# A change to a kernel

A Trainium2 kernel in raw Bass. Each change is traced through the code before it is run; then its result is given, and at the end why.

## The inputs

From the reference program:

~~~python
D_MODEL = 1024
BATCH = 1
SEQ = 512
DEPTH = 2
EPS = 1e-6
RWKV_HEADS = 8
RWKV_HEAD_DIM = 64
RWKV_DIM = RWKV_HEADS * RWKV_HEAD_DIM
DECAY_LORA = 64
AAA_LORA = 64
GATE_LORA = 160
RWKV_IN = 3 * RWKV_DIM + DECAY_LORA + AAA_LORA + GATE_LORA
GN_EPS = 64e-5
MLA_HEADS = 4
MLA_NOPE = 64
MLA_ROPE = 32
MLA_QK = MLA_NOPE + MLA_ROPE
MLA_V = 64
MLA_DIM = MLA_HEADS * MLA_V
Q_LORA = 192
KV_LORA = 128
MLA_IN = Q_LORA + KV_LORA + MLA_ROPE
ROPE_THETA = 10000.0
Q_BLOCK = 128
GMLP_GROUPS = 4
GMLP_GROUP_DIM = 64
GMLP_DIM = GMLP_GROUPS * GMLP_GROUP_DIM
CHUNK = 128
GMLP_IN = 2 * GMLP_DIM
N_IN = RWKV_IN + MLA_IN + GMLP_IN
D_MIX = RWKV_DIM + MLA_DIM + GMLP_DIM
MEM_TOKENS = 256
MEM_HEADS = 4
MEM_HEAD_DIM = 64
MEM_DIM = MEM_HEADS * MEM_HEAD_DIM
N_GROUPS = 4
EXPERTS_PER_GROUP = 8
N_EXPERTS = N_GROUPS * EXPERTS_PER_GROUP
TOP_K = 2
D_EXPERT = 512
MOE_BLOCK = 128
kernel_name = 'hybrid_rwkv7_mla_gmlp_memxattn_hmoe'
~~~

The reference program's inputs, by name, type and shape:

~~~text
x: float32 [1, 512, 1024]
mem: float32 [1, 256, 1024]
positions: int32 [1, 512]
norm_mix_g: float32 [2, 1024]
w_in: float32 [2, 1024, 2688]
shift_mu: float32 [2, 1824]
rwkv_w0: float32 [2, 512]
rwkv_w_up: float32 [2, 64, 512]
rwkv_a0: float32 [2, 512]
rwkv_a_up: float32 [2, 64, 512]
rwkv_g_up: float32 [2, 160, 512]
rwkv_k_k: float32 [2, 512]
rwkv_k_a: float32 [2, 512]
rwkv_r_k: float32 [2, 8, 64]
rwkv_ln_g: float32 [2, 512]
rwkv_ln_b: float32 [2, 512]
mla_q_norm_g: float32 [2, 192]
mla_w_uq: float32 [2, 192, 384]
mla_kv_norm_g: float32 [2, 128]
mla_w_ukv: float32 [2, 128, 512]
mla_q_g: float32 [2, 96]
mla_k_g: float32 [2, 96]
gmlp_v_norm_g: float32 [2, 256]
gmlp_ws: float32 [2, 4, 128, 128]
gmlp_b: float32 [2, 4, 128]
w_out: float32 [2, 1024, 1024]
mem_norm_g: float32 [1024]
mem_w_kv: float32 [1024, 512]
mem_k_g: float32 [64]
norm_mem_g: float32 [2, 1024]
mem_w_q: float32 [2, 1024, 256]
mem_q_g: float32 [2, 64]
mem_w_o: float32 [2, 256, 1024]
norm_ffn_g: float32 [2, 1024]
moe_w_group: float32 [2, 1024, 4]
moe_b_group: float32 [2, 4]
moe_w_expert: float32 [2, 1024, 32]
moe_b_expert: float32 [2, 32]
moe_w1: float32 [2, 32, 1024, 512]
moe_w3: float32 [2, 32, 1024, 512]
moe_w2: float32 [2, 32, 512, 1024]
~~~

## The kernel

This version passes the check below. Parts that the changes do not touch are left out, as marked.

~~~python
import numpy as np
import concourse.bass as bass
from concourse import mybir
from contextlib import ExitStack
F32 = mybir.dt.float32
I32 = mybir.dt.int32
ALU = mybir.AluOpType
ACT = mybir.ActivationFunctionType
AX = mybir.AxisListType.X
P = 128
DEPTH, SEQ, D = 2, 512, 1024
NT = SEQ // P
KD = D // P
# ... lines 14 to 18 left out
NG, NE, EPG = 4, 32, 8
DE = 512
HM = DE // P
CAP = 64
# ... lines 23 to 42 left out
class Chain:
    def __init__(self, sem):
        self.sem, self.n = sem, 0
    def on(self, eng):
        def step(ins):
            self.n += 1
            ins.then_inc(self.sem, 1)
            eng.wait_ge(self.sem, self.n)
        return step
def build(nc, xT_d, memT_d, pos_d, inv_d, colp_d, memcol_d, w_in_d, lora_d, gup_d, gup2_d, wuq_d, wukv_d, wsT_d,
          gb_d, w_out_d, wkv_d, wm_d, wr_d, br_d, we_d, out_d):
    ctx = ExitStack()
    with ctx:
# ... lines 56 to 60 left out
        def sem(name):
            stage.append(held[0].enter_context(nc.semaphore(name)))
            return stage[-1]
# ... lines 64 to 81 left out
        B = [ctx.enter_context(nc.psum_tensor(f"bank{i}", [P, 512], F32)) for i in range(8)]
        xT = sb("xT", [P, KD, SEQ])
        hT = sb("hT", [P, KD, SEQ])
        ring = sb("ring", [P, 6, 4096])
        arena = sb("arena", [P, 10880])
        ident = sb("ident", [P, P])
# ... lines 88 to 91 left out
        before = sb("before", [P, P])
# ... lines 93 to 96 left out
        scan_keep = sb("scan_keep", [P, SEQ])
        slot_iota = sb("slot_iota", [P, SEQ])
        slot0 = sb("slot0", [P, NE])
# ... lines 100 to 107 left out
        wr = sb("wr", [P, KD, NG + NE])
        brb = sb("brb", [P, NG + NE])
# ... lines 110 to 115 left out
        small = sb("small", [P, 640])
# ... lines 117 to 147 left out
        vch, ach, gch = Chain(s_vc), Chain(s_ac), Chain(s_gp)
# ... lines 149 to 152 left out
        with nc.Block() as block:
            @block.sync
            def _(eng):
# ... lines 156 to 160 left out
                eng.dma_start(small[:, 0:HALF], inv_d).then_inc(s_in, 16)
# ... lines 162 to 244 left out
            def _(eng):
# ... lines 246 to 254 left out
                eng.activation(small[:, 256:512], B[0][:, 0:MEM], ACT.Sqrt, bias=epsc[:, 0:1]).then_inc(s_mrt, 1)
# ... lines 256 to 259 left out
                for i in range(2):
                    eng.wait_ge(s_mkv, 3 + i)
                    eng.activation(memV[:, i, :], B[2 + i][:, 0:MEM], ACT.Copy).then_inc(s_mev, 1)
# ... lines 263 to 294 left out
        s_vc, s_ac, s_gp = layer_sem("dve_order_l"), layer_sem("act_order_l"), layer_sem("pool_order_l")
        vch, ach, gch = Chain(s_vc), Chain(s_ac), Chain(s_gp)
        s_par = layer_sem("params_loaded")
        s_sq, s_sqd = layer_sem("squares"), layer_sem("squares_summed")
        s_rt, s_h = layer_sem("norm_root"), layer_sem("h_ready")
# ... lines 300 to 303 left out
        s_e = [layer_sem(f"expert_weights{u}") for u in range(6)]
        with nc.Fori(0, DEPTH) as layer:
# ... lines 306 to 337 left out
            def norm_scale(eng, n0, gain):
# ... lines 339 to 341 left out
                for k in range(KD):
                    eng.scalar_tensor_tensor(out=hT[:, k, :], in0=xT[:, k, :], scalar=col(gain, k), in1=B[4][:, :],
                                             op0=ALU.mult, op1=ALU.mult).then_inc(s_h, 1)
# ... lines 345 to 390 left out
            with nc.Block() as block:
                @block.sync
                def _(eng):
# ... lines 394 to 403 left out
                    eng.dma_start(wr[:, :, :], wr_d[lay].rearrange("a p k n -> p (a k) n")).then_inc(s_par, 16)
                    eng.dma_start(brb[:, :], br_d[lay].broadcast_to([P, NG + NE])).then_inc(s_par, 16)
# ... lines 406 to 411 left out
                def _(eng):
                    a = ach.on(eng)
                    def evict(n):
# ... lines 415 to 417 left out
                        if shifted:
# ... lines 419 to 421 left out
                            eng.activation(shp[:, m % 2, 1:SEQ + 1], B[n % 4][:, :], ACT.Copy).then_inc(s_pad, 1)
                        else:
                            eng.activation(dest[j][0:w, :], B[n % 4][0:w, :], ACT.Copy).then_inc(s_pad, 1)
# ... lines 425 to 466 left out
                    for i in range(NT):
                        eng.wait_ge(s_pj, NTILE + i + 1)
                        eng.activation(gv[:, i, :], B[(NTILE + i) % 4][:, 0:256], ACT.Copy)
                        eng.activation(kr[:, i, :], B[(NTILE + i) % 4][:, 256:288], ACT.Copy).then_inc(s_pad, 1)
# ... lines 471 to 553 left out
                def _(eng):
# ... lines 555 to 589 left out
                    for n, j in enumerate(TILE_ORDER):
# ... lines 591 to 594 left out
                        for k in range(KD):
                            if n == 0:
                                eng.wait_ge(s_h, k + 1)
# ... lines 598 to 639 left out
            with nc.Block() as block:
                @block.tensor
                def _(eng):
# ... lines 643 to 656 left out
                    for n0 in (0, 2):
# ... lines 658 to 692 left out
                        for L in range(6):
                            m = level_rows(L)
                            for q in range(4):
                                if L:
                                    eng.wait_ge(s_xa, levels + 4 * (L - 1) + q + 1)
                                if L == 5:
                                    for h in range(4):
                                        last = nc.tensor.transpose(B[4 + q][:, h * P:(h + 1) * P],
                                                                   quarter(XU, q)[:, h, :], ident[:, :])
# ... lines 702 to 766 left out
                def _(eng):
                    for n0 in (0, 2):
                        if n0:
                            eng.wait_ge(s_y, n0)
                        for i in range(3 * n0, 3 * n0 + 6):
                            dst = (Vt, Bt, Kt)[i % 3][(i // 3) % 2]
                            eng.wait_ge(s_tr, i + 1)
                            eng.activation(dst, B[i % 2][:, :], ACT.Copy).then_inc(s_tc, 1)
                        for q in range(4):
                            eng.wait_ge(s_xt, 4 * n0 + q + 1)
                            eng.activation(quarter(XU, q), four(B[4 + (q + 2) % 4][:, :]),
                                           ACT.Copy).then_inc(s_xc, 1)
                        for q in range(4):
                            eng.wait_ge(s_xt, 4 * n0 + 4 + q + 1)
                            eng.activation(quarter(XL, q), four(B[4 + q][:, :]), ACT.Copy).then_inc(s_xc, 1)
                        for s in range(2):
                            eng.wait_ge(s_wb, n0 + s + 1)
                            eng.activation(flat(Wm[s]), B[s][:, :], ACT.Copy).then_inc(s_wbc, 1)
                        for s in range(2):
                            n = n0 + s
                            eng.wait_ge(s_u, n + 1)
                            eng.activation(flat(Um), B[2][:, :], ACT.Copy).then_inc(s_uc, 1)
                            if s:
                                eng.wait_ge(s_y, n)
                                eng.activation(rT[:, :, (n - 1) * P:n * P], fours(B[6][:, :]),
                                               ACT.Copy).then_inc(s_yc, 1)
                        eng.wait_ge(s_y, n0 + 2)
                        eng.activation(rT[:, :, (n0 + 1) * P:(n0 + 2) * P], fours(B[7][:, :]),
                                       ACT.Copy).then_inc(s_yc, 1)
                @block.vector
                def _(eng):
                    v = vch.on(eng)
                    k = 0
                    for n0 in (0, 2):
                        if n0:
                            eng.wait_ge(s_y, n0)
                        for s in range(2):
# ... lines 804 to 811 left out
                            v(eng.tensor_tensor(XL[s], big[s][:, :, 0, :],
                                                pair1[:, :].unsqueeze(1).to_broadcast([P, RH, P]), ALU.mult))
                            eng.tensor_tensor(XL[s], XL[s], ident[:, :].unsqueeze(1).to_broadcast([P, RH, P]),
# ... lines 815 to 819 left out
                        for L in range(6):
                            m = level_rows(L)
                            shape = [m.stop, 4, 32 >> L, 2 << L]
                            for q in range(4):
                                k += 1
                                eng.wait_ge(s_t1, k)
                                eng.tensor_tensor(odd4(quarter(T1, q)[m], L), odd4(four(B[q][m, :]), L),
                                                  lvl[m, L, :].rearrange("p (a j) -> p a j", j=2 << L)
                                                  .unsqueeze(1).to_broadcast(shape), ALU.mult).then_inc(s_tm, 1)
# ... lines 829 to 836 left out
                        for s in range(2):
# ... lines 838 to 853 left out
                            for e in range(2):
                                rows = slice(64 * e, 64 * e + 64)
                                last = eng.tensor_tensor(STb[(n + 1) % 2][rows, :, 64 * e:64 * e + 64], Stmp[rows],
                                                         fexp[rows, :, n:n + 1].to_broadcast([64, RC, RN]), ALU.mult)
                            last.then_inc(s_stc, 1)
                            if n < NT - 2:
                                v(eng.tensor_tensor(ST[:, :, :], Stmp,
                                                    fexp[:, :, n:n + 1].to_broadcast([P, RC, RN]), ALU.mult))
# ... lines 862 to 864 left out
            with nc.Block() as block:
# ... lines 866 to 885 left out
                def _(eng):
# ... lines 887 to 889 left out
                    eng.activation(small[:, 628:629], epsc[:, 0:1], ACT.Sqrt)
# ... lines 891 to 893 left out
                def _(eng):
                    v = vch.on(eng)
# ... lines 896 to 898 left out
                    for c in range(RC):
# ... lines 900 to 908 left out
                        v(eng.tensor_tensor(hT[:, c, :], X2[:, c, :], B[c][:, :], ALU.mult))
# ... lines 910 to 926 left out
            lat = small[:, 0:12]
            qk_rs = small[:, 16:48]
            g_rs = small[:, 48:64]
            mx, sm = small[:, 64:80], small[:, 80:96]
            lat_w = small[:, 100:103]
# ... lines 932 to 944 left out
            SC = float(QK) ** -0.5
            def copy_probs(eng, n):
# ... lines 947 to 950 left out
                eng.activation(PT[h % 2][:, 0:i + 1, i * P:(i + 1) * P],
                               B[2 + n % 2][:, 0:(i + 1) * P].rearrange("p (j q) -> p j q", q=P),
                               ACT.Copy).then_inc(s_pc, 1)
            def mla_out(eng, h):
                rows = slice(64 * (h % 2), 64 * (h % 2) + 64)
                eng.wait_ge(s_pv, h + 1)
                eng.activation(hT[rows, 4 + h // 2, :], B[4 + h % 2][rows, :], ACT.Copy).then_inc(s_oc, 1)
# ... lines 958 to 963 left out
            def flip_probs(eng, n):
# ... lines 965 to 967 left out
                for j in range(n % NT + 1):
                    last = nc.tensor.transpose(B[2 + n % 2][:, j * P:(j + 1) * P],
                                               Pm[n % 2][:, j * P:(j + 1) * P], ident[:, :])
                last.then_inc(s_pt, 1)
            def pv(eng, h):
# ... lines 973 to 976 left out
                for j in range(NT):
                    last = nc.tensor.matmul(B[4 + h % 2][rows, j * P:SEQ], v_sb[:, j, h * 64:(h + 1) * 64],
                                            PT[h % 2][:, j, j * P:SEQ], start=j == 0, stop=j == NT - 1)
                last.then_inc(s_pv, 1)
            with nc.Block() as block:
# ... lines 982 to 993 left out
                def _(eng):
                    g = gch.on(eng)
# ... lines 996 to 1001 left out
                    eng.tensor_tensor(wsm, wsm, mask4[:, 2:3, :].to_broadcast([P, 4, P]),
                                      ALU.mult).then_inc(s_ws, 1)
                @block.scalar
                def _(eng):
                    a = ach.on(eng)
# ... lines 1007 to 1011 left out
                    for i in range(NT):
                        eng.wait_ge(s_up, i + 1)
                        eng.wait_ge(s_l4, 1)
                        eng.activation(q_sb[:, i, :, :], B[1 + i][:, 0:384].rearrange("p (h n) -> p h n", h=HEADS),
                                       ACT.Copy, scale=lat[:, 2 * i:2 * i + 1]).then_inc(s_upc, 1)
                    for i in range(NT):
                        eng.wait_ge(s_up, 4 + i + 1)
                        src = B[(5 + i) % 8][:, :].rearrange("p (h n) -> p h n", h=HEADS)
                        eng.activation(k_sb[:, i, :, 0:NOPE], src[:, :, 0:NOPE], ACT.Copy,
                                       scale=lat[:, 2 * i + 1:2 * i + 2])
                        eng.activation(v_sb[:, i, :].rearrange("p (h n) -> p h n", h=HEADS), src[:, :, NOPE:P],
                                       ACT.Copy, scale=lat[:, 2 * i + 1:2 * i + 2]).then_inc(s_upc, 1)
# ... lines 1024 to 1027 left out
                    for z, src in enumerate((q_sb, k_sb)):
# ... lines 1029 to 1037 left out
                    for z in range(8):
                        eng.wait_ge(s_qt, z + 1)
                        dst = (qT if z < 4 else kTm)[0:QK, z % 4, :]
                        eng.activation(dst, B[z][0:QK, :], ACT.Copy,
# ... lines 1042 to 1059 left out
                def _(eng):
                    v = vch.on(eng)
                    for z, (t, c) in enumerate(((t14, 0), (cq2, 1))):
# ... lines 1063 to 1070 left out
                    cos_b = cosT[:, :, :].unsqueeze(2).to_broadcast([P, NT, HEADS, HALF])
                    sin_b = sinT[:, :, :].unsqueeze(2).to_broadcast([P, NT, HEADS, HALF])
# ... lines 1073 to 1078 left out
                    v(eng.tensor_copy(k_sb[:, :, :, NOPE:QK], kr[:, :, :].unsqueeze(2).to_broadcast(
# ... lines 1080 to 1091 left out
                    v(eng.tensor_reduce(g_rs, gsq, AX, ALU.add))
                    eng.sem_inc(s_gs, 1)
                    for z in range(2):
                        eng.wait_ge(s_r1, z + 1)
                        v(eng.tensor_reduce(qk_rs[:, 16 * z:16 * z + 16], qk_sq, AX, ALU.add))
# ... lines 1097 to 1100 left out
                    for z, t in enumerate((q_sb, k_sb)):
                        f = t.rearrange("p i h n -> p (i h) n")
                        eng.tensor_tensor(f, f, qk_rs[:, 16 * z:16 * z + 16].unsqueeze(2).to_broadcast(
                            [P, 16, QK]), ALU.mult).then_inc(s_qn, 1)
                    f = gv.rearrange("p i (g n) -> p (i g) n", n=RN)
                    eng.tensor_tensor(f, f, g_rs.unsqueeze(2).to_broadcast([P, 16, RN]), ALU.mult).then_inc(s_gn, 1)
                    n = 0
                    for h in range(HEADS):
                        for i in range(NT):
                            w = (i + 1) * P
                            eng.wait_ge(s_sc, n + 1)
                            v(eng.tensor_reduce(mx[:, n:n + 1], B[n % 2][:, 0:w], AX, ALU.max))
# ... lines 1113 to 1118 left out
                    for c in range(2):
                        eng.wait_ge(s_sp, c + 1)
                        v(eng.scalar_tensor_tensor(out=gtmp.rearrange("p (n t) -> p n t", t=P),
                                                   in0=B[6 + c][:, :].rearrange("p (n t) -> p n t", t=P),
                                                   scalar=col("gv_g", c),
                                                   in1=gbb[:, c:c + 1, :].to_broadcast([P, NT, P]),
                                                   op0=ALU.mult, op1=ALU.add))
                        v(eng.tensor_tensor(hT[:, 6 + c, :], gtmp, uT[:, c, :], ALU.mult))
                @block.tensor
                def _(eng):
# ... lines 1129 to 1149 left out
                    for z in range(8):
                        eng.wait_ge(s_qn, z // 4 + 1)
                        src = (q_sb, k_sb)[z // 4]
                        for i in range(NT):
                            last = nc.tensor.transpose(B[z][0:QK, i * P:(i + 1) * P], src[:, i, z % 4, :], ident[:, :])
# ... lines 1155 to 1167 left out
                    for h in range(HEADS):
                        for i in range(NT):
# ... lines 1170 to 1174 left out
                            nc.tensor.matmul(B[n % 2][:, w - P:w], ident[:, :], causal[:, :], start=False,
# ... lines 1176 to 1192 left out
            mxx, smx = small[:, 0:16], small[:, 16:32]
            xf = small[:, 32:48]
# ... lines 1195 to 1199 left out
            s_xf, s_xg, s_xv, s_xo = sem("x_flipped"), sem("x_flip_copied"), sem("x_pv"), sem("x_out")
            SCX = float(RN) ** -0.5
# ... lines 1202 to 1207 left out
            def expert_row(e):
                return bass.ds(layer * NE + e, 1)
# ... lines 1210 to 1212 left out
            def flip_x(eng, h):
                eng.wait_ge(s_xn, h + 1)
                if h:
                    eng.wait_ge(s_xg, 2 * h)
                for m in range(2):
                    for i in range(NT):
                        last = nc.tensor.transpose(B[4 + m][:, i * P:(i + 1) * P],
                                                   Px[h % 2][:, i, m * P:(m + 1) * P], ident[:, :])
                    last.then_inc(s_xf, 1)
            def pv_x(eng, h):
                rows = slice(64 * (h % 2), 64 * (h % 2) + 64)
                eng.wait_ge(s_xg, 2 * (h + 1))
# ... lines 1225 to 1230 left out
            def copy_x(eng, h):
                for m in range(2):
# ... lines 1233 to 1235 left out
                    eng.activation(PXT[h % 2][:, m, :], B[4 + m][:, :], ACT.Copy).then_inc(s_xg, 1)
            def out_x(eng, h):
                rows = slice(64 * (h % 2), 64 * (h % 2) + 64)
                eng.wait_ge(s_xv, h + 1)
                eng.activation(oX[rows, h // 2, :], B[6 + h % 2][rows, :], ACT.Copy).then_inc(s_xo, 1)
            def norm_x(eng, v, h):
                eng.wait_ge(s_xe, 4 * (h + 1))
                v(eng.reciprocal(smx[:, 4 * h:4 * h + 4], smx[:, 4 * h:4 * h + 4]))
                eng.tensor_tensor(Px[h % 2], Px[h % 2],
                                  smx[:, 4 * h:4 * h + 4].unsqueeze(2).to_broadcast([P, NT, MEM]),
                                  ALU.mult).then_inc(s_xn, 1)
            with nc.Block() as block:
                @block.sync
                def _(eng):
                    for j in range(3):
                        load_unit(eng, 0, j, 0, s_e[j])
                @block.tensor
                def _(eng):
                    for z in range(2):
                        eng.wait_ge(s_wo[z], 16)
                    for c in range(KD):
                        if c >= 4:
                            eng.wait_ge(s_or, c - 3)
                        for k in range(KD):
                            last = nc.tensor.matmul(B[c % 4][:, :], w_out[:, k, c * P:(c + 1) * P], hT[:, k, :],
# ... lines 1261 to 1265 left out
                    for c in range(2):
                        for k in range(KD):
                            if c == 0:
                                eng.wait_ge(s_h, KD + k + 1)
                            last = nc.tensor.matmul(B[c][:, :], wmq[:, k, c * P:(c + 1) * P], hT[:, k, :], start=k == 0,
# ... lines 1271 to 1309 left out
                def _(eng):
                    a = ach.on(eng)
# ... lines 1312 to 1337 left out
                def _(eng):
                    v = vch.on(eng)
# ... lines 1340 to 1357 left out
                    for h in range(HEADS):
                        eng.wait_ge(s_xs, h + 1)
                        for z in range(2):
                            last = eng.tensor_reduce(mxx[:, 4 * h + 2 * z:4 * h + 2 * z + 2],
                                                     B[2 * (h % 2) + z][:, :].rearrange("p (i m) -> p i m", i=2),
                                                     AX, ALU.max)
# ... lines 1364 to 1372 left out
            GE = 4
            GS = GE * CAP
            selg = [arena[:, 4096 + 1024 * z:5120 + 1024 * z].rearrange("p (i s) -> p i s", i=NT) for z in range(2)]
            xgg = [hT[:, 4 * z:4 * z + 4, :].rearrange("p c t -> p (c t)").rearrange("p (k s) -> p k s", k=KD)
                   for z in range(2)]
            hr = [arena[:, 6144 + 512 * u:6656 + 512 * u] for u in range(2)]
            sg = [arena[:, 7168 + 256 * u:7424 + 256 * u].rearrange("p (m s) -> p m s", m=HM) for u in range(2)]
            hid = [arena[:, 7680 + 256 * u:7936 + 256 * u].rearrange("p (m s) -> p m s", m=HM) for u in range(2)]
# ... lines 1381 to 1386 stand in the diff
                                    for z in range(5)]
            rankm = arena[:, 10512:10656].rearrange("p (e i) -> p e i", i=NT)
            rank = arena[:, 10656:10784].rearrange("p (i n) -> p i n", i=NT)
            gmax, gsum, m1, m2, ratio, gate1, gate2, idx, slot = [small[:, 4 * z:4 * z + 4] for z in range(9)]
            eg, goh, gt = [small[:, 64 + 16 * z:80 + 16 * z].rearrange("p (i n) -> p i n", i=NT) for z in range(3)]
            gates = em
            cntf = small[:, 128:160]
# ... lines 1394 to 1402 stand in the diff
            s_sel, s_g, s_ua = sem("selection"), sem("gathered"), sem("up_half_done")
            s_xg, s_mu, s_hr, s_th = sem("tokens_ready"), sem("up_done"), sem("up_copied"), sem("up_flipped")
            s_sg, s_hd, s_dn, s_ys = sem("silu_done"), sem("hidden_ready"), sem("down_done"), sem("rows_ready")
            s_yo = [sem(f"rows_written{u}") for u in range(2)]
            s_cb, s_cf = sem("combined"), sem("combine_flipped")
            def bc(ap, n):
                return ap.unsqueeze(2).to_broadcast([P, NT, n])
            def row(ap, n):
                return ap.unsqueeze(1).to_broadcast([P, NT, n])
            with nc.Block() as block:
                @block.sync
                def _(eng):
                    for j in range(3):
                        load_unit(eng, 1, j, 1, s_e[3 + j])
# ... lines 1417 to 1430 stand in the diff
                            kk = 4 * (z % 2) + k
                            last = nc.tensor.transpose(B[3 + z % 4][:, k * P:(k + 1) * P],
                                                       hT[:, kk, (z // 2) * P:(z // 2 + 1) * P], ident[:, :])
                        last.then_inc(s_ht, 1)
                    eng.wait_ge(s_rt2, 1)
                    for i in range(NT):
                        for j in range(i):
                            nc.tensor.matmul(B[1][:, i * NE:(i + 1) * NE], ones[:, :], M[:, j, :], start=j == 0,
                                             stop=False)
                        nc.tensor.matmul(B[1][:, i * NE:(i + 1) * NE], before[:, :], M[:, i, :], start=i == 0,
                                         stop=True)
                    for i in range(NT):
                        last = nc.tensor.matmul(B[2][:, 0:NE], ones[:, :], M[:, i, :], start=i == 0,
                                                stop=i == NT - 1)
                    last.then_inc(s_rk, 1)
# ... lines 1446 to 1451 stand in the diff
                                       ACT.Copy).then_inc(s_htc, 1)
                    eng.wait_ge(s_gd, 1)
                    eng.activation(eg, eg, ACT.Exp).then_inc(s_ge2, 1)
                    eng.wait_ge(s_ed, 1)
                    eng.activation(ratio, ratio, ACT.Exp).then_inc(s_ee, 1)
                @block.vector
                def _(eng):
# ... lines 1459 to 1465 stand in the diff
                        v(eng.tensor_tensor(out, src, bc(best, n), ALU.is_ge))
                        v(eng.scalar_tensor_tensor(out=t, in0=out, scalar=-1000.0, in1=row(slot_iota[:, 0:n], n),
                                                   op0=ALU.mult, op1=ALU.add))
                        v(eng.tensor_reduce(idx, t, AX, ALU.min))
                        v(eng.tensor_tensor(out, t, bc(idx, n), ALU.is_equal))
                    first_max(lg[:, :, 0:NG], NG, gmax, goh, gt)
                    v(eng.tensor_tensor(eg, lg[:, :, 0:NG], bc(gmax, NG), ALU.subtract))
                    eng.sem_inc(s_gd, 1)
                    v(eng.tensor_scalar(gt, goh, BIG, -BIG, ALU.mult, ALU.add))
                    v(eng.tensor_tensor(em.rearrange("p i (g n) -> p i g n", g=NG),
                                        lg[:, :, NG:NG + NE].rearrange("p i (g n) -> p i g n", g=NG),
                                        gt.unsqueeze(3).to_broadcast([P, NT, NG, EPG]), ALU.add))
                    first_max(em, NE, m1, oh1, tmp)
                    v(eng.scalar_tensor_tensor(out=em, in0=oh1, scalar=-2 * BIG, in1=em, op0=ALU.mult, op1=ALU.add))
                    first_max(em, NE, m2, oh2, tmp)
                    v(eng.tensor_tensor(M, oh1, oh2, ALU.add))
                    eng.sem_inc(s_rt2, 1)
                    v(eng.tensor_tensor(ratio, m2, m1, ALU.subtract))
                    eng.sem_inc(s_ed, 1)
                    eng.wait_ge(s_ge2, 1)
                    v(eng.tensor_reduce(gsum, eg, AX, ALU.add))
                    eng.wait_ge(s_ee, 1)
                    v(eng.scalar_tensor_tensor(out=gate1, in0=ratio, scalar=1.0, in1=gsum, op0=ALU.add, op1=ALU.mult))
                    v(eng.reciprocal(gate1, gate1))
# ... lines 1490 to 1528 stand in the diff
                        last = nc.tensor.matmul(B[0][CAP * half:CAP * half + CAP, :], sel0[:, i, :],
                                                htok[:, i, 512 * half:512 * half + 512], start=i == 0,
                                                stop=i == NT - 1)
                return last
            def pe_flip(bank, src):
                for j in range(4):
                    last = nc.tensor.transpose(bank[:, j * P:(j + 1) * P], src[:, j * P:(j + 1) * P], ident[:, :])
                return last
            def pe_up0():
                for k in range(KD):
                    o = (k % 4) * P + (k // 4) * CAP
                    for j in range(2):
                        last = nc.tensor.matmul(B[3][CAP * j:CAP * j + CAP, :], xg0[:, o:o + CAP], up_w(0, j, k),
# ... lines 1542 to 1549 left out
            def pe_up_half(u, x, half, bank):
                for k in range(4 * half, 4 * half + 4):
                    for j in range(2):
                        last = nc.tensor.matmul(bank[CAP * j:CAP * j + CAP, :], x[:, k, :], up_w(u, j, k),
                                                start=k == 0, stop=k == KD - 1)
                return last
            def pe_down(u, bank):
                for m in range(HM):
                    for half in range(2):
                        last = nc.tensor.matmul(bank[CAP * half:CAP * half + CAP, :], hid[u][:, m, :],
# ... lines 1560 to 1563 left out
            def store_rows(eng, u, e):
                for half in range(2):
                    eng.dma_start(ys_d[bass.ds(e * CAP, CAP), 512 * half:512 * half + 512],
                                  ysb[u][CAP * half:CAP * half + CAP, :]).then_inc(s_yo[u], 16)
            def select(eng, z, ranks):
                return eng.tensor_tensor(selg[z].rearrange("p i (e s) -> p i e s", e=GE),
                                         slot_iota[:, 0:CAP].unsqueeze(1).unsqueeze(1).to_broadcast([P, NT, GE, CAP]),
                                         ranks.rearrange("p e i -> p i e").unsqueeze(3).to_broadcast([P, NT, GE, CAP]),
                                         ALU.is_equal)
            GROUPS = NE // GE
            b_up, b_flip, b_down, b_gather = B[0:2], B[2:4], B[4:6], B[6:8]
            def xg_out(z, part):
                return xgg[z][:, 2 * part:2 * part + 2, :].rearrange("p k s -> p (k s)")
            with nc.Block() as block:
                @block.sync
                def _(eng):
                    eng.sem_inc(s_yo[0], 32)
                    eng.sem_inc(s_yo[1], 32)
                    def turn(g, u, more):
                        z = u % 2
                        if more:
                            eng.wait_ge(s_ua, GE * g + (u + 1))
                            load_unit(eng, z, 0, GE * g + (u + 2), s_e[3 * z])
                            eng.wait_ge(s_mu, GE * g + (u + 1))
                            load_unit(eng, z, 1, GE * g + (u + 2), s_e[3 * z + 1])
                            eng.wait_ge(s_dn, GE * g + (u + 1))
                            load_unit(eng, z, 2, GE * g + (u + 2), s_e[3 * z + 2])
                        eng.wait_ge(s_ys, GE * g + (u + 3))
                        store_rows(eng, z, GE * g + u)
                    with eng.Fori(0, GROUPS - 1) as g:
                        for u in range(GE):
                            turn(g, u, True)
                    for u in range(GE):
                        turn(GROUPS - 1, u, u < GE - 2)
                    for z in range(2):
# ... lines 1599 to 1620 stand in the diff
                            if u >= 2:
                                eng.wait_ge(s_xg, GE * g + (GE + u - 1))
                            pe_gather_k(1 - z, 2 * u, b_gather[u % 2])
                        eng.wait_ge(s_hr, GE * g + (u + 1))
                        pe_flip(b_flip[w], hr[w]).then_inc(s_th, 1)
                        if more:
                            pe_gather_k(1 - z, 2 * u + 1, b_gather[u % 2]).then_inc(s_g, 1)
                        eng.wait_ge(s_e[3 * w + 2], 32 * g + 16 * (u // 2 + 1))
# ... lines 1629 to 1641 stand in the diff
                        w = u % 2
                        eng.wait_ge(s_mu, GE * g + (u + 1))
                        eng.activation(hr[w], b_up[w][:, :], ACT.Copy).then_inc(s_hr, 1)
                        eng.wait_ge(s_th, GE * g + (u + 1))
                        eng.activation(sg[w], up_half(b_flip[w], 0), ACT.Silu).then_inc(s_sg, 1)
                    with eng.Fori(0, GROUPS) as g:
                        eng.activation(small[:, 628:629], epsc[:, 2:3], ACT.Silu)
                        for u in range(GE):
                            turn(g, u)
                @block.vector
                def _(eng):
                    eng.sem_inc(s_ys, 2)
                    select(eng, 0, rankm[:, 0:GE, :]).then_inc(s_sel, 1)
                    select(eng, 1, rankm[:, GE:2 * GE, :]).then_inc(s_sel, 1)
# ... lines 1656 to 1661 stand in the diff
                        eng.wait_ge(s_yo[w], 64 * g + 32 * (u // 2 + 1))
                        eng.tensor_copy(ysb[w], b_down[w][:, :]).then_inc(s_ys, 1)
                    def turn(g, z, u, more):
                        w = u % 2
                        eng.wait_ge(s_sg, GE * g + (u + 1))
                        eng.tensor_tensor(hid[w], sg[w], up_half(b_flip[w], 1), ALU.mult).then_inc(s_hd, 1)
                        if more:
                            eng.wait_ge(s_g, GE * g + (GE + u + 1))
                            eng.tensor_copy(xg_out(1 - z, u), b_gather[u % 2][:, :]).then_inc(s_xg, 1)
                            if u == 0:
                                select(eng, z, rankm[:, bass.ds(GE * (g + 2), GE), :]).then_inc(s_sel, 1)
                        rows_out(g, u)
                    with eng.Fori(0, GROUPS // 2 - 1) as gg:
                        for z in range(2):
                            for u in range(GE):
                                turn(2 * gg + z, z, u, True)
                    for z in range(2):
                        for u in range(GE):
                            turn(GROUPS - 2 + z, z, u, z == 0)
            o_sem = {x: sem("more_" + x) for x in ("w", "sel", "g", "xr", "tx", "xg", "up", "hr", "th", "sg", "hid",
                                                   "dn", "ys", "sp", "spt", "spc", "add")}
            n_more = nc.values_load(more_n, min_val=0, max_val=MORE - 1)
            with nc.If(n_more > 0):
                with nc.Fori(0, n_more) as j:
                    e = nc.values_load(smalli[0:1, bass.ds(16 + j, 1)], min_val=0, max_val=NE - 1)
                    b = nc.values_load(smalli[0:1, bass.ds(32 + j, 1)], min_val=1, max_val=SEQ // CAP - 1)
                    with nc.Block() as block:
# ... lines 1689 to 1694 left out
                        def _(eng):
# ... lines 1696 to 1710 left out
                            for k in range(KD):
                                rows = slice(CAP * (k // 4), CAP * (k // 4) + CAP)
                                nc.tensor.matmul(B[k][:, :], ysb[0][rows, (k % 4) * P:(k % 4 + 1) * P],
                                                 spread[rows, :], start=True,
                                                 stop=True).then_inc(o_sem["add"], 1)
                        @block.scalar
                        def _(eng):
                            eng.wait_ge(o_sem["g"], 1)
                            eng.activation(xr0, B[0][:, :], ACT.Copy).then_inc(o_sem["xr"], 1)
                            eng.wait_ge(o_sem["up"], 1)
                            eng.activation(hr[0], B[3][:, :], ACT.Copy).then_inc(o_sem["hr"], 1)
# ... lines 1722 to 1724 left out
                            eng.activation(spread, B[1][:, :], ACT.Copy).then_inc(o_sem["spc"], 1)
                        @block.vector
                        def _(eng):
                            eng.tensor_tensor(
                                sel0,
                                slot_iota[:, bass.ds(b * CAP, CAP)].unsqueeze(1).to_broadcast([P, NT, CAP]),
                                rankm[:, bass.ds(e, 1), :].rearrange("p a i -> p (a i)").unsqueeze(2)
                                .to_broadcast([P, NT, CAP]), ALU.is_equal).then_inc(o_sem["sel"], 1)
                            eng.wait_ge(o_sem["sel"], 1)
                            for half in range(2):
                                last = eng.tensor_tensor(
                                    hr[1].rearrange("p (i a s) -> p i a s", i=NT, a=2)[:, :, half, :], sel0,
                                    gates[:, :, bass.ds(e, 1)].to_broadcast([P, NT, CAP]), ALU.mult)
# ... lines 1738 to 1745 left out
                                eng.wait_ge(o_sem["add"], k + 1)
# ... lines 1747 to 1757 left out
            with nc.Block() as block:
                @block.gpsimd
                def _(eng):
                    for i in range(NT):
                        for k in range(2):
                            eng.indirect_dma_start(out=yg[k][i], out_offset=None, in_=ys_d,
                                                   in_offset=bass.IndirectOffsetOnAxis(ap=slots_i[k][:, i:i + 1],
                                                                                       axis=0)).then_inc(s_ygs[i], 16)
                @block.vector
                def _(eng):
                    v = vch.on(eng)
                    for i in range(NT):
                        eng.wait_ge(s_ygs[i], 32 * layer + 32)
                        v(eng.tensor_scalar(yg[0][i], yg[0][i], gate1[:, i:i + 1], None, ALU.mult))
                        eng.scalar_tensor_tensor(out=yg[0][i], in0=yg[1][i], scalar=gate2[:, i:i + 1], in1=yg[0][i],
# ... lines 1773 to 1777 left out
                def _(eng):
                    for i in range(NT):
                        eng.wait_ge(s_cb, i + 1)
                        for half in range(2):
                            for k in range(4):
                                kk = 4 * half + k
                                last = nc.tensor.transpose(B[2 * i + half][:, k * P:(k + 1) * P],
                                                           yg[0][i][:, kk * P:(kk + 1) * P], ident[:, :])
# ... lines 1786 to 1795 left out
def pack(inputs):
    c = np.ascontiguousarray
    L = DEPTH
# ... lines 1799 to 1819 left out
    wr = np.concatenate([i["moe_w_group"], i["moe_w_expert"]], 2).reshape(L, 8, P, NG + NE).transpose(0, 2, 1, 3)
# ... lines 1821 to 1828 left out
    up = np.stack([rows(i[f"moe_w{j}"].reshape(L * NE, D, DE)).reshape(L * NE, P, 2, 2048) for j in (1, 3)], 3)
    down = rows(i["moe_w2"].reshape(L * NE, DE, D))
    we = np.concatenate([up.reshape(L * NE, P, 2, 4096), down[:, :, None]], 2)
    out = {
        "xT": i["x"][0].T.reshape(KD, P, SEQ).transpose(1, 0, 2),
# ... lines 1834 to 1841 left out
        "wr": wr,
# ... lines 1843 to 1846 left out
def kernel(**inputs):
# ... lines 1848 to 1854 left out
    out = nc.dram_tensor("out_xT", (P, KD, SEQ), F32, kind="ExternalOutput").ap()
# ... lines 1856 to 1858 left out
    return np.ascontiguousarray(got.transpose(1, 0, 2).reshape(D, SEQ).T)[None]
~~~

## The check

Each version is built for the chip and then run in the instruction-level simulator with its race detector on. The run must end, and the outputs must be finite and agree with the reference within bounds. A version can fail by a data race, a semaphore race, a deadlock, NaN or inf, wrong values, a read of memory that it has not written, or a refusal by the build. The simulator fills memory that was never written with NaN and refuses most reads of bytes that still belong to an earlier tile. The race detector takes semaphore waits and drains, with what follows from them, as order. Queue order serves between TensorE's matmuls and transposes, except in the row-tile case below; on another engine it does not order a compute instruction's write after an earlier compute instruction's read, whatever the distance. It also counts as data races, when nothing orders them, two engines on one PSUM bank and 32-partition quadrant, reads included; two matmuls from different row tiles of one tiling mode into one bank and quadrant; and two Pool instructions in which different Q7 cores both read or both write the same 16 partitions, the cores being counted from each operand's start partition. A wait on an engine's compute instruction covers its earlier compute instructions. Most reads of SBUF or PSUM bytes last written under another tensor's name are refused, padding included.

## Change 1, to the kernel above

~~~diff
--- before.py
+++ after.py
@@ -1381,6 +1381,7 @@
             ysb = [arena[:, 8192 + 512 * u:8704 + 512 * u] for u in range(2)]
             sel0 = arena[:, 4096:4352].rearrange("p (i s) -> p i s", i=NT)
             xr0 = arena[:, 9216:9728]
+            lgT = arena[0:36, 9216:9728]
             xg0, spread = hT[:, 0, :], hT[:, 1, :]
             lg = arena[:, 9728:9872].rearrange("p (i n) -> p i n", i=NT)
             em, oh1, oh2, M, tmp = [arena[:, 9872 + 128 * z:10000 + 128 * z].rearrange("p (i n) -> p i n", i=NT)
@@ -1394,9 +1395,10 @@
             slots_i = [smalli[:, 4 * k:4 * k + 4] for k in range(2)]
             MORE = 2 * SEQ // CAP
             more_e, more_b, more_n = smalli[0:1, 16:16 + MORE], smalli[0:1, 32:32 + MORE], smalli[0:1, 48:49]
-            more_x, more_cum = cntf[0:1, :], small[0:1, 160:192]
+            more_x, more_cum, more_c = cntf[0:1, :], small[0:1, 160:192], small[0:1, 224:256]
             more_f, more_s = small[0:1, 192:192 + MORE], small[0:1, 208:208 + MORE]
-            more_t = arena[0:1, 4096:4096 + MORE * NE].rearrange("p (j e) -> p j e", e=NE)
+            more_t = arena[0:1, 9216:9216 + MORE * NE].rearrange("p (j e) -> p j e", e=NE)
+            s_lt, s_ltc = sem("logits_by_expert"), sem("logits_copied")
             s_lg, s_ht, s_htc = sem("logits"), sem("h_flipped"), sem("h_token_major")
             s_gd, s_ge2, s_rt2, s_rk = sem("group_logits"), sem("group_exps"), sem("chosen"), sem("ranks")
             s_ed, s_ee = sem("expert_difference"), sem("expert_ratio")
@@ -1417,14 +1419,17 @@
                 @block.tensor
                 def _(eng):
                     norm_spread(eng, 2)
-                    for i in range(NT):
-                        for k in range(KD):
-                            if i == 0:
-                                eng.wait_ge(s_h, 2 * KD + k + 1)
-                            last = nc.tensor.matmul(B[0][:, i * 36:(i + 1) * 36], hT[:, k, i * P:(i + 1) * P],
-                                                    wr[:, k, :], start=k == 0, stop=k == KD - 1)
-                    last.then_inc(s_lg, 1)
+                    for k in range(KD):
+                        eng.wait_ge(s_h, 2 * KD + k + 1)
+                        last = nc.tensor.matmul(B[0][0:36, :], wr[:, k, :], hT[:, k, :], start=k == 0, stop=k == KD - 1)
+                    last.then_inc(s_lt, 1)
                     for z in range(2 * NT):
+                        if z == 2:
+                            eng.wait_ge(s_ltc, 1)
+                            for i in range(NT):
+                                last = nc.tensor.transpose(B[7][:, i * 36:(i + 1) * 36], lgT[:, i * P:(i + 1) * P],
+                                                           ident[0:36, 0:36])
+                            last.then_inc(s_lg, 1)
                         if z >= 4:
                             eng.wait_ge(s_htc, z - 3)
                         for k in range(4):
@@ -1446,6 +1451,8 @@
                 @block.scalar
                 def _(eng):
                     norm_root(eng, 2)
+                    eng.wait_ge(s_lt, 1)
+                    eng.activation(lgT, B[0][0:36, :], ACT.Copy).then_inc(s_ltc, 1)
                     for z in range(2 * NT):
                         eng.wait_ge(s_ht, z + 1)
                         eng.activation(htok[:, z // 2, 512 * (z % 2):512 * (z % 2) + 512], B[3 + z % 4][:, :],
@@ -1459,7 +1466,7 @@
                     v = vch.on(eng)
                     norm_scale(eng, 2, "g_ffn")
                     eng.wait_ge(s_lg, 1)
-                    v(eng.tensor_tensor(lg, B[0][:, 0:144].rearrange("p (i n) -> p i n", i=NT), row(brb[:, :], 36),
+                    v(eng.tensor_tensor(lg, B[7][:, 0:144].rearrange("p (i n) -> p i n", i=NT), row(brb[:, :], 36),
                                         ALU.add))
                     def first_max(src, n, best, out, t):
                         v(eng.tensor_reduce(best, src, AX, ALU.max))
@@ -1490,39 +1497,10 @@
                     v(eng.tensor_tensor(gate2, gate1, ratio, ALU.mult))
                     eng.wait_ge(s_rk, 1)
                     v(eng.tensor_scalar(tmp, M, 1e5, -1e5, ALU.mult, ALU.add))
+                    v(eng.tensor_copy(more_c, B[2][0:1, 0:NE]))
                     v(eng.tensor_copy(rank, B[1][:, 0:128].rearrange("p (i n) -> p i n", i=NT)))
                     v(eng.tensor_tensor(rankm[:, 0:NE, :].rearrange("p e i -> p i e"), rank, tmp, ALU.add))
                     v(eng.memset(rankm[:, NE:NE + GE, :], -1e5))
-                    v(eng.tensor_tensor(gates, oh1, bc(gate1, NE), ALU.mult))
-                    v(eng.tensor_tensor(tmp, oh2, bc(gate2, NE), ALU.mult))
-                    v(eng.tensor_tensor(gates, gates, tmp, ALU.add))
-                    for k, (oh, gate) in enumerate(((oh1, gate1), (oh2, gate2))):
-                        v(eng.tensor_tensor(tmp, rank, oh, ALU.mult))
-                        v(eng.tensor_reduce(slot, tmp, AX, ALU.add))
-                        v(eng.tensor_scalar(idx, slot, float(CAP), None, ALU.is_lt))
-                        v(eng.tensor_tensor(gate, gate, idx, ALU.mult))
-                        v(eng.tensor_tensor(tmp, oh, row(slot0[:, :], NE), ALU.mult))
-                        v(eng.tensor_reduce(idx, tmp, AX, ALU.add))
-                        v(eng.scalar_tensor_tensor(out=slot, in0=slot, scalar=float(CAP - 1), in1=idx,
-                                                   op0=ALU.min, op1=ALU.add))
-                        v(eng.tensor_copy(slots_i[k], slot))
-                    v(eng.memset(more_x, 0.0))
-                    for b in range(1, SEQ // CAP):
-                        v(eng.scalar_tensor_tensor(out=more_x, in0=B[2][0:1, 0:NE], scalar=float(b * CAP), in1=more_x,
-                                                   op0=ALU.is_gt, op1=ALU.add))
-                    v(eng.tensor_tensor_scan(more_cum, scan_keep[0:1, 1:1 + NE], more_x, 0.0, ALU.mult, ALU.add))
-                    v(eng.tensor_copy(more_n, more_cum[:, NE - 1:NE]))
-                    v(eng.tensor_tensor(more_t, slot_iota[0:1, 0:MORE].unsqueeze(2).to_broadcast([1, MORE, NE]),
-                                        more_cum.unsqueeze(1).to_broadcast([1, MORE, NE]), ALU.is_ge))
-                    v(eng.tensor_reduce(more_f, more_t, AX, ALU.add))
-                    v(eng.tensor_scalar(more_f, more_f, float(NE - 1), None, ALU.min))
-                    v(eng.tensor_copy(more_e, more_f))
-                    v(eng.tensor_tensor(more_t, more_t, more_x.unsqueeze(1).to_broadcast([1, MORE, NE]), ALU.mult))
-                    v(eng.tensor_reduce(more_s, more_t, AX, ALU.add))
-                    v(eng.scalar_tensor_tensor(out=more_f, in0=more_s, scalar=-1.0, in1=slot_iota[0:1, 1:1 + MORE],
-                                               op0=ALU.mult, op1=ALU.add))
-                    v(eng.tensor_scalar(more_f, more_f, float(SEQ // CAP - 1), None, ALU.min))
-                    v(eng.tensor_copy(more_b, more_f))
             def pe_gather0():
                 for i in range(NT):
                     for half in range(2):
@@ -1599,22 +1577,24 @@
                         eng.wait_ge(s_yo[z], 32 * (NE // 2 + 1))
                 @block.tensor
                 def _(eng):
-                    eng.wait_ge(s_sel, 1)
-                    for part in range(GE):
+                    def gather_part(part):
                         if part >= 2:
                             eng.wait_ge(s_xg, part - 1)
                         for k in (2 * part, 2 * part + 1):
                             last = pe_gather_k(0, k, b_gather[part % 2])
                         last.then_inc(s_g, 1)
-                    def turn(g, z, u, more):
+                    def tokens(z, u):
+                        return xgg[z][:, :, CAP * u:CAP * u + CAP]
+                    def first_half(g, z, u):
                         w = u % 2
-                        x = xgg[z][:, :, CAP * u:CAP * u + CAP]
+                        eng.wait_ge(s_e[3 * w], 32 * g + 16 * (u // 2 + 1))
+                        pe_up_half(w, tokens(z, u), 0, b_up[w]).then_inc(s_ua, 1)
+                    def turn(g, z, u, more, last):
+                        w = u % 2
                         if u == 0:
                             eng.wait_ge(s_xg, GE * g + GE)
-                        eng.wait_ge(s_e[3 * w], 32 * g + 16 * (u // 2 + 1))
-                        pe_up_half(w, x, 0, b_up[w]).then_inc(s_ua, 1)
                         eng.wait_ge(s_e[3 * w + 1], 32 * g + 16 * (u // 2 + 1))
-                        pe_up_half(w, x, 1, b_up[w]).then_inc(s_mu, 1)
+                        pe_up_half(w, tokens(z, u), 1, b_up[w]).then_inc(s_mu, 1)
                         if more:
                             if u == 0:
                                 eng.wait_ge(s_sel, g + 2)
@@ -1629,13 +1609,25 @@
                         eng.wait_ge(s_ys, GE * g + (u + 1))
                         eng.wait_ge(s_hd, GE * g + (u + 1))
                         pe_down(w, b_down[w]).then_inc(s_dn, 1)
+                        if u < GE - 1:
+                            first_half(g, z, u + 1)
+                        elif not last:
+                            eng.wait_ge(s_xg, GE * g + 2 * GE)
+                            first_half(g + 1, 1 - z, 0)
+                    eng.wait_ge(s_sel, 1)
+                    gather_part(0)
+                    gather_part(1)
+                    eng.wait_ge(s_xg, 2)
+                    first_half(0, 0, 0)
+                    gather_part(2)
+                    gather_part(3)
                     with eng.Fori(0, GROUPS // 2 - 1) as gg:
                         for z in range(2):
                             for u in range(GE):
-                                turn(2 * gg + z, z, u, True)
+                                turn(2 * gg + z, z, u, True, False)
                     for z in range(2):
                         for u in range(GE):
-                            turn(GROUPS - 2 + z, z, u, z == 0)
+                            turn(GROUPS - 2 + z, z, u, z == 0, z == 1)
                 @block.scalar
                 def _(eng):
                     def turn(g, u):
@@ -1656,6 +1648,37 @@
                     for part in range(GE):
                         eng.wait_ge(s_g, part + 1)
                         eng.tensor_copy(xg_out(0, part), b_gather[part % 2][:, :]).then_inc(s_xg, 1)
+                    v = vch.on(eng)
+                    v(eng.tensor_tensor(gates, oh1, bc(gate1, NE), ALU.mult))
+                    v(eng.tensor_tensor(tmp, oh2, bc(gate2, NE), ALU.mult))
+                    v(eng.tensor_tensor(gates, gates, tmp, ALU.add))
+                    for k, (oh, gate) in enumerate(((oh1, gate1), (oh2, gate2))):
+                        v(eng.tensor_tensor(tmp, rank, oh, ALU.mult))
+                        v(eng.tensor_reduce(slot, tmp, AX, ALU.add))
+                        v(eng.tensor_scalar(idx, slot, float(CAP), None, ALU.is_lt))
+                        v(eng.tensor_tensor(gate, gate, idx, ALU.mult))
+                        v(eng.tensor_tensor(tmp, oh, row(slot0[:, :], NE), ALU.mult))
+                        v(eng.tensor_reduce(idx, tmp, AX, ALU.add))
+                        v(eng.scalar_tensor_tensor(out=slot, in0=slot, scalar=float(CAP - 1), in1=idx,
+                                                   op0=ALU.min, op1=ALU.add))
+                        v(eng.tensor_copy(slots_i[k], slot))
+                    v(eng.memset(more_x, 0.0))
+                    for b in range(1, SEQ // CAP):
+                        v(eng.scalar_tensor_tensor(out=more_x, in0=more_c, scalar=float(b * CAP), in1=more_x,
+                                                   op0=ALU.is_gt, op1=ALU.add))
+                    v(eng.tensor_tensor_scan(more_cum, scan_keep[0:1, 1:1 + NE], more_x, 0.0, ALU.mult, ALU.add))
+                    v(eng.tensor_copy(more_n, more_cum[:, NE - 1:NE]))
+                    v(eng.tensor_tensor(more_t, slot_iota[0:1, 0:MORE].unsqueeze(2).to_broadcast([1, MORE, NE]),
+                                        more_cum.unsqueeze(1).to_broadcast([1, MORE, NE]), ALU.is_ge))
+                    v(eng.tensor_reduce(more_f, more_t, AX, ALU.add))
+                    v(eng.tensor_scalar(more_f, more_f, float(NE - 1), None, ALU.min))
+                    v(eng.tensor_copy(more_e, more_f))
+                    v(eng.tensor_tensor(more_t, more_t, more_x.unsqueeze(1).to_broadcast([1, MORE, NE]), ALU.mult))
+                    v(eng.tensor_reduce(more_s, more_t, AX, ALU.add))
+                    v(eng.scalar_tensor_tensor(out=more_f, in0=more_s, scalar=-1.0, in1=slot_iota[0:1, 1:1 + MORE],
+                                               op0=ALU.mult, op1=ALU.add))
+                    v(eng.tensor_scalar(more_f, more_f, float(SEQ // CAP - 1), None, ALU.min))
+                    v(eng.tensor_copy(more_b, more_f))
                     def rows_out(g, u):
                         w = u % 2
                         eng.wait_ge(s_dn, GE * g + (u + 1))
~~~

### Trace

1. Hunks in order.
- Names: `lgT = arena[0:36, 9216:9728]`, the bytes of `xr0`.
- Scratch: `more_c = small[0:1, 224:256]`; `more_t` moves from arena 4096 to 9216; semaphores `s_lt` and `s_ltc` are new.
- Router PE: logits go transposed into `B[0][0:36, :]`; at z == 2 four transposes go into `B[7]`, then `s_lg`.
- Router ACT: copies `B[0][0:36, :]` to `lgT`.
- Router DVE: reads `B[7]`; adds a copy of `B[2]` to `more_c`; the gates/slots/overflow tail leaves.
- Expert PE: the first up half of the next expert is issued early; the gather prologue is split.
- Expert DVE: the tail arrives after the four gather copies.

2. Arena map in columns: `selg` 4096–6144, `hr` to 7168, `sg` to 7680, `hid` to 8192, `ysb` to 9216, `xr0` to 9728, `lg` to 9872, five 128-wide maps to 10512, `rankm` to 10656, `rank` to 10784. `more_t` needs MORE*NE = 16*32 = 512 columns, exactly 9216–9728. `lgT` is dead once the router block ends, and `xr0` is written only in the overflow block. In `small`, `more_s` ends at 224 and `more_c` ends at 256, so they do not meet; the printed ACT warm-up uses column 628.

3. Are the new matmuls legal and oriented correctly? Stationary `wr[:, k, :]` is [128,36], moving `hT[:, k, :]` is [128,512], output [36,512] fp32, one full bank. k runs 0..7 with start at 0 and stop at 7, in one group. Each k waits for `s_h` at 2*KD + k + 1, so the last waits 24. The transpose takes `lgT[:, i*P:(i+1)*P]` [36,128] with a 36x36 identity, both from partition 0, and gives [128,36] at columns 36i. Four of them fill 0–144 on all 128 partitions, just what DVE reads. Layout is token on partition and expert on column, as before.

4. Could the `B[0]` to `lgT` to `B[7]` path race or stall? PE: `last.then_inc(s_lt, 1)`, then z = 0 and 1 into B[3] and B[4], then `eng.wait_ge(s_ltc, 1)`. ACT: after `norm_root`, waits `s_lt`, copies, increments `s_ltc`, then waits `s_ht` 1. PE never waits for `s_htc` before z = 4, so there is no cycle. z = 1 writes B[4], which `norm_scale` reads; the 24th `s_h` came before, so those reads are complete. ACT reading B[0] shares no bank with PE in B[3], B[4]. B[7] gets only these four transposes in the printed block, because htok uses 3 + z % 4, at most 6; DVE reads it after `s_lg`. All four start at row 0, so they are one row tile.

5. Where norm squares live is in omitted lines, possibly the arena. The order holds regardless: squares feed the norm, the norm feeds `s_h`, `s_h` feeds the matmuls and these feed `s_lt`, so the write of `lgT` follows.

6. The moved tail: inputs `oh1`, `oh2`, `gate1`, `gate2`, `rank` are written in the router block by chained DVE instructions. Does anything in between overwrite them? `select` writes `selg`; `xg_out` writes hT; ACT writes `hr`, `sg`. None meets them. `gates = em` has no later reader until overflow. The old tail read `B[2][0:1, 0:NE]`, and B[2] is now `b_flip[0]`; the tail reads `more_c` instead, copied after `s_rk`. No PSUM operand remains in it. The old `more_t` address would have met `selg`; the new one does not.

7. The chain: `v = vch.on(eng)` continues the same counter; each op waits for its own increment. The tail sits outside the `Fori`, so its counts are Python constants met once per layer, as the other `v` blocks are. The Trainium skill's VectorE page warns that a same-engine read after write needs a semaphore; each tail step waits. Consumers (`values_load`, the overflow block, the indirect gather) lie after this Block. The final `more_b` has been waited for.

8. Prologue of expert PE: `s_sel` 1; parts 0 and 1 go into B[6], B[7]; wait `s_xg` 2; `first_half(0, 0, 0)`. It reads k = 0..3 of `xgg[0]`, and part p supplies k = 2p and 2p+1, so parts 0 and 1 suffice. DVE may then write k = 4..7 while PE reads k = 0..3: disjoint. Part 2 into B[6] needs `s_xg` 1 and part 3 into B[7] needs 2, both met. Turn 0 waits `s_xg` 4 before the second half.

9. Does the split accumulation survive? Half 0 starts two groups in one bank, partitions 0–63 and 64–127. The PSUM page of the Trainium skill says a starting matmul clears only its bank and the quadrants it writes, so j = 1 leaves j = 0 alone. Between the halves PE writes only B[6], B[7] in the prologue, and later nothing. ACT reads `b_up` after `s_mu`.

10. Bank reuse: at the end of turn u, `first_half` of u+1 writes `b_up[(u+1)%2]`, last read by ACT for expert u-1. Turn u waited `s_hr` at 4g+u+1, which covers it. First trip: u = 0 writes B[1], untouched in this block. Wrap: u = 3 then expert 0 of g+1 writes B[0], read for u = 2; `s_hr` 4g+4 covers it.

11. Weights: expert 2's first half needs `s_e[0]` at 32. Sync's turn 0 issues that load after `s_ua` 1, given in the prologue. PE needs it only at the end of turn 1. At the wrap, `s_e[0]` 32(g+1)+16 comes from sync turn u = 2 after `s_ua` 4g+3. Sync's turn must first finish `s_ys` of u = 1, at 4g+4; DVE gives it after `s_dn` 4g+2. No cycle. Each `s_ua` increment still belongs to the same expert in order, so a load cannot overwrite weights still being read.

12. The new wait `s_xg >= GE * g + 2 * GE`: for g = 0 it is 8. DVE's turn u = 3 copies part 3 of the next group, making 8, before `rows_out` waits `s_dn`. It needs `s_g` 8, issued by PE before its down matmul, and `s_sg`, fed by flips already issued. At a middle g = 3 the value is 20, equally reached. The last call of g = 6 is `(…, True, False)` with z = 0, reading `xgg[1]` after 32; g = 7 has `last` true and skips it.

13. Can DVE overwrite tokens early? In group g+1 it writes `xgg[z]` after `s_g` of gathers PE issues after all of group g's up halves; an `s_g` wait covers the earlier reads.

14. Forecast: no fault found. The riskiest new access is the early `first_half(g + 1, 1 - z, 0)` on tokens and on `b_up[0]`; it is closed by `eng.wait_ge(s_xg, GE * g + 2 * GE)` and the turn's `s_hr` wait. Remaining doubt lies in omitted lines, such as semaphore clearing for the two new names. A pass is expected.

Verdict before the run: it passes the check (chance of passing: 88 in 100).

### Result

The version passed the check.

## Why change 1 passed

A near version failed with a data race:

~~~text
PsumBankConflict: PSUM bank conflict (core 0): DVE READ(bank2) and the earlier PE WRITE(bank2) both use PSUM bank 2, partitions 0-31, and nothing orders them: the earlier instruction is PE instruction #1644 and engine DVE is only synchronized with PE instructions through #1628.
Prior Instruction I-4413 :  PE Matmult out=[dt.float32@bank2_set+384:[[512, 128], [1, 128]]] in=[dt.float32@ident_set:[[128, 128], [1, 128]], dt.float32@arena_set+6528:[[10880, 128], [1, 128]]] start_tensor_calc=True stop_tensor_calc=True is_transpose=True tile_size=(128, 128) tile_position=(0, 0)  update:S[up_flipped]++1
[cut]
~~~

From that version to this one:

~~~diff
--- before.py
+++ after.py
@@ -1396,5 +1396,5 @@
             MORE = 2 * SEQ // CAP
             more_e, more_b, more_n = smalli[0:1, 16:16 + MORE], smalli[0:1, 32:32 + MORE], smalli[0:1, 48:49]
-            more_x, more_cum = cntf[0:1, :], small[0:1, 160:192]
+            more_x, more_cum, more_c = cntf[0:1, :], small[0:1, 160:192], small[0:1, 224:256]
             more_f, more_s = small[0:1, 192:192 + MORE], small[0:1, 208:208 + MORE]
             more_t = arena[0:1, 9216:9216 + MORE * NE].rearrange("p (j e) -> p j e", e=NE)
@@ -1498,4 +1498,5 @@
                     eng.wait_ge(s_rk, 1)
                     v(eng.tensor_scalar(tmp, M, 1e5, -1e5, ALU.mult, ALU.add))
+                    v(eng.tensor_copy(more_c, B[2][0:1, 0:NE]))
                     v(eng.tensor_copy(rank, B[1][:, 0:128].rearrange("p (i n) -> p i n", i=NT)))
                     v(eng.tensor_tensor(rankm[:, 0:NE, :].rearrange("p e i -> p i e"), rank, tmp, ALU.add))
@@ -1664,5 +1665,5 @@
                     v(eng.memset(more_x, 0.0))
                     for b in range(1, SEQ // CAP):
-                        v(eng.scalar_tensor_tensor(out=more_x, in0=B[2][0:1, 0:NE], scalar=float(b * CAP), in1=more_x,
+                        v(eng.scalar_tensor_tensor(out=more_x, in0=more_c, scalar=float(b * CAP), in1=more_x,
                                                    op0=ALU.is_gt, op1=ALU.add))
                     v(eng.tensor_tensor_scan(more_cum, scan_keep[0:1, 1:1 + NE], more_x, 0.0, ALU.mult, ALU.add))
~~~

The easiest break is the router tail moved after the gathers. Before the change it counted overflow blocks from `B[2][0:1, 0:NE]`, but in the expert block `b_up, b_flip, b_down, b_gather = B[0:2], B[2:4], B[4:6], B[6:8]` makes bank 2 `b_flip[0]`. PE's first turn flips `hr[0]` into it while DVE runs the tail, and no tail line waits for that flip.

`v(eng.tensor_copy(more_c, B[2][0:1, 0:NE]))` keeps it right: it runs after `s_rk` and is waited for through `v`. The first `select` then raises `s_sel`, which PE awaits before any expert work. The tail reads only SBUF.

The near version lacks the copy and reads bank 2 in the `more_x` loop. Its message shows a PE transpose from `arena_set+6528`, which is `hr[0]` column 384, updating `up_flipped`, and an unordered DVE read of bank 2. That read is likely the `scalar_tensor_tensor`; the message is cut. The rule, two engines on one bank and quadrant need order, is in the message and on the PSUM page. The flip would also overwrite the counts. In the kernel before the change, the tail stood in the router block, before any flip. The new semaphores' clearing is not printed.

On a chip. No chip run of this version is shown, and a pass in the simulator leaves that open.

The trace in hindsight. The forecast was right. Step 6 decided it: "B[2] is now `b_flip[0]`; the tail reads `more_c` instead, copied after `s_rk`", which is the pair in the near version's message. Recounting `s_xg` (8, 20, 32), `s_e[0]` (32, then 32(g+1)+16), `s_ys` 4g+4 against `s_dn` 4g+2, and the arena columns agrees with the code. Step 5 rested on left-out lines about the squares, and step 14 left open the clearing of the two new semaphores; the run settles both for the simulator only. Step 6 could have named what orders the copy before PE: the `s_sel` wait.

To carry over. When work that reads PSUM moves into a later phase, check which role that bank has there and whether another engine reads or writes it meanwhile; if so, the two accesses need order, for instance by copying the value out, with order, before the phase starts.
